# A change to a kernel

A Trainium2 kernel in Tile. Each change is traced through the code before it is run; then its result is given, and at the end why.

## The inputs

From the reference program:

~~~python
D_MODEL = 1024
BATCH = 1
SEQ = 1024
DEPTH = 1
D_MIX = D_MODEL
MLA_HEADS = 4
MLA_NOPE = 128
MLA_ROPE = 64
MLA_V = 128
MLA_WIDTH = MLA_HEADS * MLA_V
Q_LORA = 256
KV_LORA = 128
ROPE_THETA = 10000.0
Q_BLOCK = 128
RW_HEAD = 64
RW_WIDTH = D_MIX - MLA_WIDTH
RW_HEADS = RW_WIDTH // RW_HEAD
W_LORA = 64
A_LORA = 64
RW_GN_EPS = 64e-5
NORM_EPS = 1e-6
MLA_COLS = Q_LORA + KV_LORA + MLA_ROPE
RW_SHIFT_COLS = 3 * RW_WIDTH + W_LORA + A_LORA
GATE_COLS = D_MIX
D_IN = MLA_COLS + RW_SHIFT_COLS + GATE_COLS
kernel_name = 'hymba_mla_rwkv7_sandwich'
_first_inputs = setup_inputs
_narrow_inputs = setup_inputs
~~~

The reference program's inputs, by name, type and shape:

~~~text
x: float32 [1, 1024, 1024]
positions: int32 [1, 1024]
norm_pre_g: float32 [1, 1024]
w_in: float32 [1, 1024, 3136]
mla_q_norm_g: float32 [1, 256]
mla_w_uq: float32 [1, 256, 768]
mla_kv_norm_g: float32 [1, 128]
mla_w_ukv: float32 [1, 128, 1024]
rw_mu: float32 [1, 1664]
rw_w0: float32 [1, 512]
rw_w2: float32 [1, 64, 512]
rw_a0: float32 [1, 512]
rw_a2: float32 [1, 64, 512]
rw_k_k: float32 [1, 512]
rw_k_a: float32 [1, 512]
rw_r_k: float32 [1, 8, 64]
rw_ln_g: float32 [1, 512]
rw_ln_b: float32 [1, 512]
w_out: float32 [1, 1024, 1024]
norm_post_g: float32 [1, 1024]
~~~

## The kernel

This version passes the check below.

~~~python
import contextlib
import math
import concourse.bass as bass
import concourse.tile as tile
from concourse import mybir
F32 = mybir.dt.float32
F32R = mybir.dt.float32r
BF16 = mybir.dt.bfloat16
I32 = mybir.dt.int32
AF = mybir.ActivationFunctionType
ALU = mybir.AluOpType
AX = mybir.AxisListType
PSUM = bass.MemoryType.PSUM
DRAM = bass.MemoryType.DRAM
T = 1024
D = 1024
HALF = 512
CH = 64
NCH = HALF // CH
CO_R, CO_K, CO_V, CO_X, CO_Z = 448, 960, 1472, 1984, 2112
EPS = 1e-6
GN_EPS = 64e-5
LAM = math.exp(-0.5)
SCALE = 192 ** -0.5
V_MU_R, V_MU_K, V_MU_V, V_MU_X = 0, 4, 8, 12
V_W0, V_A0, V_KK, V_KA, V_RK, V_LG, V_LB = 13, 17, 21, 25, 29, 33, 37
V_PRE, V_QG, V_KVG = 41, 49, 51
NV = 52
C_ID, C_MA, C_CA, C_BO, C_CE, C_IF = 0, 128, 256, 384, 512, 640
NC_ = 672
TWO_PI_PARTS = (6.28125, 0.001934051513671875, 1.2552365660667419e-06, 1.5893254712295857e-08)
def hymba_layer(tc, *args):
    with tc.block(name="layer", schedule_with_timeline_sim=True):
        layer(tc, *args)
def layer(tc, x, pos, w_in, w_out, w_uq, w_ukv, vecs, w2, a2, consts, post_g, out):
    nc = tc.nc
    V, S, G, PE, SP = nc.vector, nc.scalar, nc.gpsimd, nc.tensor, nc.sync
    uid = [0]
    def alloc(pool, shape, tag, dt=F32, bufs=None):
        uid[0] += 1
        kw = {} if bufs is None else {"bufs": bufs}
        return pool.tile(list(shape), dt, tag=tag, name=f"{tag}_{uid[0]}", **kw)
    def rstd(ss, scale):
        G.tensor_scalar(ss, ss, scale, EPS, ALU.mult, ALU.add)
        return G.tensor_tensor(ss, ss, mhalf[:, 0:ss.shape[-1]], ALU.pow)
    def bc(ap, shape):
        return ap.to_broadcast(list(shape))
    with tc.tile_pool(name="sb", bufs=1) as cp, \
            tc.tile_pool(name="psum", bufs=2, space=PSUM) as PP, \
            tc.tile_pool(name="dr", bufs=1, space=DRAM) as dp:
        def pj(shape=(128, 512)):
            return alloc(PP, shape, "pj", bufs=4)
        def wk(shape=(128, 512)):
            return alloc(PP, shape, "wk", bufs=2)
        def chp(shape=(128, 512)):
            return alloc(PP, shape, "ch", bufs=2)
        cst = alloc(cp, (128, NC_), "cst")
        vec = alloc(cp, (128, NV), "vec")
        def load_x(t):
            xh = [alloc(cp, (128, 512), tag) for tag in (("v", "sq"), ("sg", "cs"), ("a", "k"), ("kf", "r"))[t % 4]]
            for i in range(2):
                SP.dma_start(xh[i], x[t * 128:(t + 1) * 128, i * 512:(i + 1) * 512])
            return xh
        xs = {t: load_x(t) for t in range(2)}
        SP.dma_start(cst, consts)
        SP.dma_start(vec, vecs)
        ident = cst[:, C_ID:C_ID + 128]
        maskA = cst[:, C_MA:C_MA + 128]
        causal = cst[:, C_CA:C_CA + 128]
        bones = cst[:, C_BO:C_BO + 128]
        center = cst[:, C_CE:C_CE + 128]
        invf = cst[:, C_IF:C_IF + 32]
        epst = alloc(cp, (128, 2), "epst")
        V.memset(epst[:, 0:1], EPS)
        V.memset(epst[:, 1:2], GN_EPS)
        scmask = alloc(cp, (128, NCH * 65), "scmask", BF16)
        G.memset(scmask, 1.0)
        G.memset(scmask[:, 0::65], 0.0)
        mhalf = alloc(cp, (128, 2), "mhalf")
        V.memset(mhalf, -0.5)
        omm = alloc(cp, (128, 13), "omm")
        V.tensor_scalar(omm, vec[:, 0:13], -1.0, 1.0, ALU.mult, ALU.add)
        oka = alloc(cp, (128, 4), "oka")
        V.tensor_scalar(oka, vec[:, V_KA:V_KA + 4], -0.5, 1.0, ALU.mult, ALU.add)
        hka = alloc(cp, (128, 4), "hka")
        V.tensor_scalar_mul(hka, vec[:, V_KA:V_KA + 4], 0.5)
        nkk = alloc(cp, (128, 4), "nkk")
        V.tensor_scalar_mul(nkk, vec[:, V_KK:V_KK + 4], -0.5)
        hwa = alloc(cp, (128, 8), "hwa")
        V.tensor_scalar_mul(hwa, vec[:, V_W0:V_W0 + 8], 0.5)
        hln = vec[:, V_LG:V_LG + 8]
        plast = alloc(cp, (128, 13), "plast")
        V.memset(plast, 0.0)
        id2 = alloc(cp, (128, 64), "id2")
        for r in (slice(0, 64), slice(64, 128)):
            G.tensor_copy(id2[r], ident[r, r])
        Sst = alloc(cp, (128, 4, 64), "Sst")
        V.memset(Sst, 0.0)
        zs = alloc(dp, (D, T), "zs")
        yrw = alloc(dp, (HALF, T), "yrw")
        cTd = alloc(dp, (2, 128, 2, 3, HALF), "cTd")
        bvd = alloc(dp, (2, 4, 128, HALF), "bvd")
        krd = alloc(dp, (2, 128, 4, 64), "krd")
        E = locals()
        ops = recurrence(tc, E)
        ops.update(attention(tc, E))
        done = {}
        for op in " ".join(PROGRAM).split():
            name = op.rstrip("0123456789")
            with contextlib.ExitStack() as stack:
                for first in BEHIND.get(op, "").split():
                    for ins in done[first]:
                        stack.enter_context(tc.issue_after(ins.ins))
                done[op] = ops[name](*(int(i) for i in op[len(name):]))
PROGRAM = (
    "A0 X0 Z00 P00 E00 B Z01 P01 E01 Z02 P02 E02 P03 E03 I0 M0 Z03 Z04 Z05 Y06 A1 F0 C0 N00 G00 N01 G01 T0 X1",
    "P10 Z10 E10 Z11 P11 E11 Z12 P12 E12 P13 E13 I1 F1 C1 N10 G10 N11 G11 M1 Z13 T1 W Z14 Z15 Z16 Z17 U K J Q0",
    "Q1 Q2 Q3 S",
)
BEHIND = {"X0": "A0", "F0": "A1", "Z11": "C0", "K": "F1", "S": "U", "B": "E00"}
def recurrence(tc, E):
    nc = tc.nc
    V, S, G, PE, SP = nc.vector, nc.scalar, nc.gpsimd, nc.tensor, nc.sync
    alloc, bc = E["alloc"], E["bc"]
    vec, omm, oka, hka, nkk, hwa, hln, plast, Sst = (
        E[k] for k in ("vec", "omm", "oka", "hka", "nkk", "hwa", "hln", "plast", "Sst"))
    ident, maskA, bones, center, scmask, id2 = (E[k] for k in ("ident", "maskA", "bones", "center", "scmask", "id2"))
    epst, x, w_in, w2, a2 = (E[k] for k in ("epst", "x", "w_in", "w2", "a2"))
    zs, yrw, cTd, krd, bvd = (E[k] for k in ("zs", "yrw", "cTd", "krd", "bvd"))
    P1, pj, wk, chp = E["cp"], E["pj"], E["wk"], E["chp"]
    def col(c):
        return vec[:, c:c + 1]
    ev = (slice(0, 64), slice(64, 128))
    le = [(l, e) for l in range(2) for e in range(2)]
    uH = alloc(P1, (128, 8, HALF), "uH", F32R)
    uL = alloc(P1, (128, 8, HALF), "uL", F32R)
    def stage_a(h):
        first = None
        for pr in range(2):
            xs = []
            for q in range(2):
                t = h * 4 + pr * 2 + q
                xh = E["xs"].pop(t, None) or E["load_x"](t)
                ss = alloc(P1, (128, 2), "ss1", bufs=4)
                for i in range(2):
                    junk = alloc(P1, (128, 512), "q", BF16)
                    S.activation(junk, xh[i], AF.Square, accum_out=ss[:, i:i + 1])
                G.tensor_tensor(ss[:, 0:1], ss[:, 0:1], ss[:, 1:2], ALU.add)
                norm = E["rstd"](ss[:, 0:1], 1.0 / D)
                for i in range(2):
                    if h:
                        S.activation(xh[i], xh[i], AF.Copy, scale=ss[:, 0:1])
                    else:
                        V.tensor_scalar(xh[i], xh[i], ss[:, 0:1], 1.0, ALU.mult, ALU.mult)
                xs.append(xh)
            for k2 in range(4):
                ps = pj((128, 2, 256))
                for kk in range(2):
                    kb = k2 * 2 + kk
                    for q in range(2):
                        turned = PE.transpose(ps[:, kk, q * 128:(q + 1) * 128], xs[q][kb // 4][:, (kb % 4) * 128:(kb % 4 + 1) * 128], ident)
                for kk in range(2):
                    kb = k2 * 2 + kk
                    sl = slice(pr * 256, pr * 256 + 256)
                    S.activation(uH[:, kb, sl], ps[:, kk], AF.Copy, scale=col(V_PRE + kb))
                    V.scalar_tensor_tensor(uL[:, kb, sl], ps[:, kk], col(V_PRE + kb),
                                           uH[:, kb, sl].bitcast(F32), ALU.mult, ALU.subtract)
            first = first or turned
        return norm, first
    keys = [None]
    def load_w(src, shape):
        wf = alloc(P1, shape, "wf", bufs=3)
        SP.dma_start(wf, src)
        w_ = alloc(P1, (shape[0], 2) + shape[1:], "w", F32R, bufs=2)
        wh, wl = w_[:, 0], w_[:, 1]
        S.copy(wh, wf)
        n = shape[1]
        for i in range(0, n, max(1, n // 4)):
            sl = slice(i, i + max(1, n // 4))
            if shape[2] > 256:
                for j in range(0, shape[2], 224):
                    js = slice(j, j + 224)
                    G.tensor_tensor(wl[:, sl, js], wf[:, sl, js], wh[:, sl, js].bitcast(F32), ALU.subtract)
            else:
                G.tensor_tensor(wl[:, sl], wf[:, sl], wh[:, sl].bitcast(F32), ALU.subtract)
        return wh, wl
    def proj(c0):
        wh, wl = load_w(w_in[:, c0:c0 + 128].rearrange("(k p) n -> p k n", p=128), (128, 8, 128))
        ps = pj()
        n = 0
        for kb in range(8):
            for w_, u_ in ((wh, uH), (wh, uL), (wl, uH)):
                keys[0] = PE.matmul(ps, w_[:, kb], u_[:, kb], start=(n == 0), stop=(n == 23))
                n += 1
        return ps
    def shifted(ps, vi, tag, bufs):
        o = alloc(P1, (128, 512), tag, bufs=bufs)
        S.activation(o, ps, AF.Copy, scale=omm[:, vi:vi + 1])
        V.scalar_tensor_tensor(o[:, 1:512], ps[:, 0:511], col(vi), o[:, 1:512], ALU.mult, ALU.add)
        S.activation(o[:, 0:1], plast[:, vi:vi + 1], AF.Identity, bias=o[:, 0:1], scale=col(vi))
        S.copy(plast[:, vi:vi + 1], ps[:, 511:512])
        return o
    def lora_load():
        lorat = alloc(P1, (128, 4, 512), "lora", F32R)
        lora.update(w=(lorat[:, 0], lorat[:, 1]), a=(lorat[:, 2], lorat[:, 3]))
        for nm, src in (("w", w2), ("a", a2)):
            wf = alloc(P1, (128, 512), "wf", bufs=3)
            SP.dma_start(wf[0:64], src)
            SP.dma_start(wf[64:128], src)
            wh, wl = lora[nm]
            G.tensor_scalar(wh, wf, 1.0, 1.0, ALU.mult, ALU.mult)
            G.tensor_tensor(wl, wf, wh.bitcast(F32), ALU.subtract)
    def lora_in(h):
        px = shifted(proj(CO_X), V_MU_X, "v", 1)
        th = alloc(P1, (128, 512), "sq")
        S.activation(th[0:64], px[0:64], AF.Tanh)
        xw = alloc(P1, (128, 512), "xw", F32R)
        xa = alloc(P1, (128, 512), "xa", F32R)
        V.tensor_copy(xw[0:64], th[0:64])
        V.tensor_tensor(xw[64:128], th[0:64], xw[0:64].bitcast(F32), ALU.subtract)
        V.tensor_copy(xa[64:128], px[64:128])
        V.tensor_tensor(xa[0:64], px[64:128], xa[64:128].bitcast(F32), ALU.subtract)
        xx[h] = xw, xa
    def lora_mm(nm, xx, cb):
        wh, wl = lora[nm]
        ps = pj()
        PE.matmul(ps, wh[:, cb * 128:(cb + 1) * 128], xx, start=True, stop=False)
        PE.matmul(ps, wl[:, cb * 128:(cb + 1) * 128], xx, start=False, stop=True)
        return ps
    def half_tiles(h):
        AB = alloc(P1, (128, 2, 2, NCH, 128), "AB")
        gs = [dict(
            LS=alloc(P1, (128, 2, NCH, 2, 128), "LS", bufs=2),
            BK=alloc(P1, (128, 2, NCH, 2, 64), "BK", bufs=2),
            AB=AB[:, :, g],
            SV=alloc(P1, (128, NCH, 2, 2, 64), "SV", bufs=2),
        ) for g in range(2)]
        return dict(
            g=gs, AB=AB,
            Dg=alloc(P1, (128, 4, NCH), "Dg", bufs=2),
            sa=alloc(E["dp"], (2, 2, 2, 2, NCH, 32, 32), f"sa{h}"),
        )
    def prep(h, xx, cb, gt):
        LS, Dg = gt["g"][cb // 2]["LS"][:, cb % 2], gt["Dg"][:, cb]
        xw, xa = xx
        pk = proj(CO_K + cb * 128) if (h, cb) == (0, 0) else None
        if pk is not None:
            stack = tc.issue_after(keys[0].ins)
        else:
            stack = contextlib.nullcontext()
        with stack:
            pw = lora_mm("w", xw, cb)
        sg = alloc(P1, (128, NCH, 65), "sg")
        G.memset(sg[:, :, 0:1], 0.0)
        S.activation(sg[:, :, 1:65], pw.rearrange("p (c t) -> p c t", t=64), AF.Tanh, bias=hwa[:, cb:cb + 1], scale=0.5)
        G.tensor_scalar(sg[:, :, 1:65], sg[:, :, 1:65], 0.5, 0.5, ALU.mult, ALU.add)
        pa = lora_mm("a", xa, cb)
        a = alloc(P1, (128, 512), "a")
        S.activation(a, pa, AF.Tanh, bias=hwa[:, 4 + cb:5 + cb], scale=0.5)
        cs = alloc(P1, (128, NCH, 65), "cs")
        V.tensor_tensor_scan(cs.rearrange("p c t -> p (c t)"), scmask, sg.rearrange("p c t -> p (c t)"),
                             0.0, ALU.mult, ALU.add)
        Ed = sg
        S.activation(Ed, cs, AF.Exp, scale=-LAM)
        Ei = cs[:, :, 1:65]
        S.activation(Ei, Ei, AF.Exp, scale=LAM)
        V.tensor_copy(Dg, Ed[:, :, 64])
        k = shifted(proj(CO_K + cb * 128) if pk is None else pk, V_MU_K + cb, "k", 1)
        sq = alloc(P1, (128, 512), "sq")
        S.activation(sq, k, AF.Square, scale=col(V_KK + cb))
        kf = alloc(P1, (128, 512), "kf")
        G.tensor_scalar(kf, a, hka[:, cb:cb + 1], oka[:, cb:cb + 1], ALU.mult, ALU.add)
        V.tensor_tensor(kf, k, kf, ALU.mult)
        aE = a
        V.scalar_tensor_tensor(aE.rearrange("p (c t) -> p c t", t=64), a.rearrange("p (c t) -> p c t", t=64), 1.0, Ei,
                               ALU.add, ALU.mult)
        pl = alloc(P1, (128, NCH, 3, 64), "pl")
        k3 = k.rearrange("p (c t) -> p c t", t=64)
        V.scalar_tensor_tensor(pl[:, :, 1], k3, nkk[:, cb:cb + 1], aE.rearrange("p (c t) -> p c t", t=64),
                               ALU.mult, ALU.mult)
        kf3 = kf.rearrange("p (c t) -> p c t", t=64)
        V.tensor_tensor(pl[0:64, :, 2], kf3[0:64], Ei[0:64], ALU.mult)
        V.tensor_tensor(pl[64:128, :, 0], kf3[64:128], Ei[64:128], ALU.mult)
        for e in range(2):
            r = slice(e * 64, e * 64 + 64)
            V.scalar_tensor_tensor(LS[r, :, e, 0:64], k3[r], vec[r, V_KK + cb:V_KK + cb + 1], Ed[r, :, 0:64],
                                   ALU.mult, ALU.mult)
        rr = shifted(proj(CO_R + cb * 128), V_MU_R + cb, "r", 1)
        r3 = rr.rearrange("p (c t) -> p c t", t=64)
        for e in range(2):
            r = slice(e * 64, e * 64 + 64)
            V.tensor_tensor(LS[r, :, e, 64:128], r3[r], Ed[r, :, 1:65], ALU.mult)
        rk = alloc(P1, (128, 512), "q")
        V.scalar_tensor_tensor(rk, rr, col(V_RK + cb), kf, ALU.mult, ALU.mult)
        pss = (wk if (h, cb) == (1, 0) else chp)((128, 4, 2))
        for w_ in range(4):
            PE.matmul(pss[:, w_], sq[:, w_ * 128:(w_ + 1) * 128], bones[:, 0::64], start=True, stop=True)
        rt = alloc(P1, (128, 4, 2), "rt", bufs=2)
        V.tensor_scalar_max(rt, pss, 1e-24)
        V.reciprocal(rt, rt)
        rn = alloc(P1, (128, NCH), "rn", bufs=2)
        for e in range(2):
            for i in range(2):
                S.copy(rn[e * 64:e * 64 + 64, i::2], rt[i * 64:i * 64 + 64, :, e])
        rs = alloc(P1, (128, NCH, 2), "rs", bufs=2)
        G.memset(rs, 1.0)
        G.tensor_copy(rs[0:64, :, 0], rn[0:64])
        G.tensor_copy(rs[64:128, :, 1], rn[64:128])
        mks = []
        for c4 in range(0, NCH, 4):
            mk = alloc(P1, (128, 4, 128), "st", bufs=2)
            for ci in range(4):
                S.activation(mk[:, ci], maskA, AF.Copy, scale=rn[:, c4 + ci:c4 + ci + 1])
            mks.append(mk)
        v = shifted(proj(CO_V + cb * 128), V_MU_V + cb, "v", 1)
        return dict(rs=rs, mks=mks, rk=rk, v=v, pl=pl)
    def units(h, cb, gt, made):
        l = cb % 2
        LS, BK, AB = (gt["g"][cb // 2][k][:, l] for k in ("LS", "BK", "AB"))
        SV, Dg = gt["g"][cb // 2]["SV"][:, :, :, l], gt["Dg"][:, cb]
        rs, mks, rk, v, pl = (made[k] for k in ("rs", "mks", "rk", "v", "pl"))
        pairs = []
        for c4 in range(0, NCH, 4):
            mk = mks[c4 // 4]
            pE = [wk((128, 4, 128)) for _ in range(2)]
            with tc.manual_schedule(engines={PE.engine}):
                for ci in range(4):
                    for e in range(2):
                        pair = PE.matmul(pE[e][:, ci], pl[ev[e], c4 + ci, 1 - e:3 - e].rearrange("p a b -> p (a b)"),
                                  LS[ev[e], c4 + ci, e, :], start=True, stop=True)
            pairs.append(pair)
            for e in range(2):
                r, o = slice(e * 64, e * 64 + 64), slice(64 - e * 64, 128 - e * 64)
                V.tensor_tensor(AB[r, c4:c4 + 4], pE[e][r], mk[r], ALU.mult)
                V.tensor_tensor(LS[o, c4:c4 + 4, e, :], pE[e][o],
                                bc(maskA[o].unsqueeze(1), (64, 4, 128)), ALU.mult)
        dD = alloc(P1, (128, NCH, 64), "r")
        G.tensor_tensor(dD, bc(id2.unsqueeze(1), (128, NCH, 64)), bc(Dg.unsqueeze(2), (128, NCH, 64)), ALU.mult)
        pB = [wk((128, NCH, 64)) for _ in range(2)]
        with tc.manual_schedule(engines={PE.engine}):
            for c in range(NCH):
                for e in range(2):
                    turned = PE.matmul(pB[e][:, c], pl[ev[e], c, 1 - e:3 - e].rearrange("p a b -> p (a b)"), dD[ev[e], c],
                                       start=True, stop=True)
        for e in range(2):
            V.tensor_tensor(BK[:, :, e], pB[e], bc(rs[:, :, e:e + 1], (128, NCH, 64)), ALU.mult)
        for e in range(2):
            for b in range(2):
                p0 = e * 64 + b * 32
                SP.dma_start(gt["sa"][e, b, l, cb // 2].rearrange("c j t -> j c t"),
                             AB[p0:p0 + 32, :, b * 32:b * 32 + 32])
        pb = pj()
        with tc.issue_after(pairs[0].ins) if (h, cb) == (0, 0) else contextlib.nullcontext():
            PE.matmul(pb, bones, rk, start=True, stop=True)
        bv = alloc(P1, (128, 512), "st", bufs=2)
        end = V.tensor_tensor(bv, pb, v, ALU.mult)
        SP.dma_start(bvd[h, cb], bv)
        pv = chp((128, 4, 128))
        for w_ in range(4):
            PE.matmul(pv[:, w_], v[:, w_ * 128:(w_ + 1) * 128], center, start=True, stop=True)
        S.copy(SV[64:128, 0::2, 0, :], pv[0:64, :, 0:64])
        V.tensor_copy(SV[64:128, 1::2, 0, :], pv[64:128, :, 0:64])
        S.copy(SV[0:64, 0::2, 1, :], pv[0:64, :, 64:128])
        V.tensor_copy(SV[0:64, 1::2, 1, :], pv[64:128, :, 64:128])
        return (end,)
    def inverse(h, gt):
        sa = gt["sa"]
        sx = alloc(E["dp"], (2, 2, 2, 2, NCH, 32, 32), f"sx{h}")
        st = alloc(E["dp"], (2, 2, 2, 2, NCH, 32, 32), f"st{h}")
        rows = "e b l g c i j -> (e b l g c) i j"
        XA = alloc(P1, (128, 2, 1024), "XA")
        X = XA[:, 0].rearrange("p (i c) -> p i c", c=32)
        At = XA[:, 1].rearrange("p (i c) -> p i c", c=32)
        SP.dma_start(At, sa.rearrange(rows))
        G.memset(XA[:, 0], 0.0)
        G.memset(XA[:, 0, 0::33], 1.0)
        for j in range(31):
            n, w = 31 - j, j + 1
            tmp = alloc(P1, (128, 256), "tmp")
            t3 = tmp[:, 0:n * w].rearrange("p (n w) -> p n w", w=w)
            V.tensor_tensor(t3, bc(At[:, j, j + 1:32].unsqueeze(2), (128, n, w)),
                            bc(X[:, j, 0:w].unsqueeze(1), (128, n, w)), ALU.mult)
            V.tensor_tensor(X[:, j + 1:32, 0:w], X[:, j + 1:32, 0:w], t3, ALU.add)
        V.tensor_copy(At, X.rearrange("p i c -> p c i"))
        SP.dma_start(sx.rearrange(rows), X)
        SP.dma_start(st.rearrange(rows), At)
        FX = alloc(P1, (128, 2048), "XA")
        X1 = FX[:, 0:1024].rearrange("p (l g c j) -> p l g c j", l=2, g=2, j=32)
        X2T, F = (FX[:, o:o + 512].rearrange("p (g c j) -> p g c j", g=2, j=32) for o in (1024, 1536))
        for e in range(2):
            SP.dma_start(X1[e * 64:e * 64 + 32].rearrange("p l g c j -> p (l g c) j"),
                         sx[e, 0].rearrange("l g c i j -> i (l g c) j"))
        for e, l in ((0, 0), (1, 0), (0, 1), (1, 1)):
            q = (e * 2 + l) * 32
            SP.dma_start(X2T[q:q + 32].rearrange("p g c j -> p (g c) j"), st[e, 1, l].rearrange("g c i j -> i (g c) j"))
        for b in range(2):
            for e in range(2):
                p0 = e * 64 + b * 32
                SP.dma_start(gt["AB"][p0:p0 + 32, :, :, :, b * 32:b * 32 + 32].rearrange("p l g c j -> p (l g c) j"),
                             st[e, b].rearrange("l g c i j -> i (l g c) j"))
        gt["XF"] = X1, X2T, F
    def finish(h, gt):
        X1, X2T, F = gt["XF"]
        for g in range(2):
            AB = gt["g"][g]["AB"]
            pF = chp((128, NCH, 32))
            for c in range(NCH):
                for l, e in le:
                    q = (e * 2 + l) * 32
                    r = slice(e * 64, e * 64 + 32)
                    PE.matmul(pF[q:q + 32, c], AB[r, l, c, 32:64], X1[r, l, g, c], start=True, stop=True)
            V.tensor_copy(F[:, g], pF)
            for l in range(2):
                pG = chp((128, NCH, 32))
                for c in range(NCH):
                    for e in range(2):
                        q = slice((e * 2 + l) * 32, (e * 2 + l) * 32 + 32)
                        PE.matmul(pG[e * 64:e * 64 + 32, c], F[q, g, c], X2T[q, g, c], start=True, stop=True)
                ends = (V.tensor_copy(AB[0:32, l, :, 32:64], pG[0:32]), S.copy(AB[64:96, l, :, 32:64], pG[64:96]))
        return ends
    def chain(h, gt):
        for g in range(2):
            for e in range(2):
                G.tensor_copy(gt["g"][g]["SV"][ev[e], 0, e], Sst[ev[e], 2 * g:2 * g + 2])
        parts = [tuple(gt["g"][g][k] for k in ("LS", "BK", "AB", "SV")) +
                 (Sst[:, 2 * g:2 * g + 2], gt["Dg"][:, 2 * g:2 * g + 2]) for g in range(2)]
        for c in range(NCH):
            pY = wk((128, 2, 2, 64))
            pcs = [chp((128, 3, 2, 64)) for _ in range(2)]
            Rs = [alloc(P1, (128, 2, 64), "Rs", bufs=2) for _ in range(2)]
            SD = [alloc(P1, (128, 2, 64), "SD", bufs=2) for _ in range(2)]
            for (LS, BK, AB, SV, St, Dg), pc, R_, D_ in zip(parts, pcs, Rs, SD):
                for l, e in le:
                    PE.matmul(pc[ev[e], 0, l], LS[:, l, c, e, 0:64], SV[:, c, e, l], start=(l == 0), stop=False,
                              skip_group_check=True)
                S.copy(R_, pc[:, 0])
                for e in range(2):
                    G.tensor_tensor(D_[ev[e]], SV[ev[e], c, e], bc(Dg[ev[e], :, c:c + 1], (64, 2, 64)), ALU.mult)
            for g, (LS, BK, AB, SV, St, Dg) in enumerate(parts):
                for l, e in le:
                    PE.matmul(pY[ev[e], g, l], LS[:, l, c, e, 64:128], SV[:, c, e, l], start=(g == 0 and l == 0), stop=False,
                              skip_group_check=True)
            for (LS, BK, AB, SV, St, Dg), pc, R_ in zip(parts, pcs, Rs):
                for l, e in le:
                    PE.matmul(pc[ev[e], 1, l], AB[ev[e], l, c, 0:64], R_[ev[e], l], start=False, stop=False,
                              skip_group_check=True)
                S.copy(SV[ev[0], c, 0], pc[ev[0], 1])
                V.tensor_copy(SV[ev[1], c, 1], pc[ev[1], 1])
            for (LS, BK, AB, SV, St, Dg), pc, D_ in zip(parts, pcs, SD):
                for l, e in le:
                    PE.matmul(pc[ev[e], 2, l], BK[:, l, c, e], SV[:, c, e, l], start=False, stop=True, skip_group_check=True)
                for e in range(2):
                    dst = SV[ev[e], c + 1, e] if c + 1 < NCH else St[ev[e]]
                    V.tensor_tensor(dst, pc[ev[e], 2], D_[ev[e]], ALU.add)
            for g, (LS, BK, AB, SV, St, Dg) in enumerate(parts):
                for l, e in le:
                    end = PE.matmul(pY[ev[e], g, l], AB[ev[e], l, c, 64:128], SV[ev[e], c, e, l], start=False,
                                    stop=True, skip_group_check=True)
            for g in range(2):
                S.copy(parts[g][3][:, c, 0], pY[:, g])
        return (end,)
    def group_norm(h, g, gt):
        y, sq = gt["g"][g]["SV"][:, :, 0], gt["g"][g]["SV"][:, :, 1]
        ss = alloc(P1, (128, NCH, 2), "gss", bufs=2)
        for c4 in range(0, NCH, 4):
            cs = slice(c4, c4 + 4)
            S.activation(sq[:, cs], y[:, cs], AF.Square)
            V.tensor_reduce(ss[:, cs], sq[:, cs], axis=AX.X, op=ALU.add)
        G.tensor_scalar(ss, ss, 1.0 / 64, GN_EPS, ALU.mult, ALU.add)
        G.tensor_tensor(ss, ss, bc(E["mhalf"][:, 0:1].unsqueeze(2), (128, NCH, 2)), ALU.pow)
        for c4 in range(0, NCH, 4):
            cs = slice(c4, c4 + 4)
            V.tensor_tensor(y[:, cs], y[:, cs], bc(ss[:, cs].unsqueeze(3), (128, 4, 2, 64)), ALU.mult)
        for l in range(2):
            for e in range(2):
                SP.dma_start(sq[ev[l], :, e], bvd[h, 2 * g + l, ev[e]].rearrange("p (c t) -> p c t", t=64))
    def outputs(h, g, gt):
        SV = gt["g"][g]["SV"]
        pT = [chp((128, NCH, 64)) for _ in range(2)]
        with tc.manual_schedule(engines={PE.engine}):
            for c in range(NCH):
                for e in range(2):
                    PE.transpose(pT[e][:, c], SV[ev[e], c, 0].rearrange("p l v -> p (l v)"), ident[ev[e], ev[e]])
        for e in range(2):
            o = SV[:, :, 1, e]
            V.scalar_tensor_tensor(o, pT[e], hln[:, 2 * g + e:2 * g + e + 1], o, ALU.mult, ALU.add)
            b = (2 * g + e) * 128
            SP.dma_start(yrw[b:b + 128, h * HALF:(h + 1) * HALF].rearrange("p (c t) -> p c t", t=64), o)
    def mla_in(h):
        pss = [pj((128, 448)) for _ in range(4)]
        for k2 in range(4):
            wh, wl = load_w(w_in[k2 * 256:(k2 + 1) * 256, 0:448].rearrange("(k p) n -> p k n", p=128), (128, 2, 448))
            for t in range(4):
                tk = slice(t * 128, (t + 1) * 128)
                for kk in range(2):
                    kb = k2 * 2 + kk
                    PE.matmul(pss[t], uH[:, kb, tk], wh[:, kk], start=(kb == 0), stop=False, skip_group_check=True)
                    PE.matmul(pss[t], uH[:, kb, tk], wl[:, kk], start=False, stop=False, skip_group_check=True)
                    PE.matmul(pss[t], uL[:, kb, tk], wh[:, kk], start=False, stop=(kb == 7), skip_group_check=True)
        cqs = []
        for t in range(4):
            cq = alloc(P1, (128, 384), "cq", bufs=4)
            kr = alloc(P1, (128, 64), "kr", bufs=2)
            ss = alloc(P1, (128, 2), "mss", bufs=4)
            junk = alloc(P1, (128, 1024), "q", BF16)
            S.activation(junk[:, 0:256], pss[t][:, 0:256], AF.Square, accum_out=ss[:, 0:1])
            S.activation(junk[:, 256:384], pss[t][:, 256:384], AF.Square, accum_out=ss[:, 1:2])
            S.copy(kr, pss[t][:, 384:448])
            S.copy(cq, pss[t][:, 0:384])
            SP.dma_start(krd[h, :, t], kr)
            G.tensor_scalar(ss[:, 0:1], ss[:, 0:1], 0.5, 1.0, ALU.mult, ALU.mult)
            E["rstd"](ss, 1.0 / 128)
            cqs.append((cq, ss))
        return cqs
    def mla_tail(h, cqs):
        for t, (cq, ss) in enumerate(cqs):
            S.activation(cq[:, 0:256], cq[:, 0:256], AF.Copy, scale=ss[:, 0:1])
            S.activation(cq[:, 256:384], cq[:, 256:384], AF.Copy, scale=ss[:, 1:2])
            ps = pj((128, 3, 128))
            for b in range(3):
                PE.transpose(ps[:, b], cq[:, b * 128:(b + 1) * 128], ident)
            cT = cq.rearrange("p (b t) -> p b t", t=128)
            cL = alloc(P1, (128, 3, 128), (("xw", "xa", "q", "st"), ("kf", "r", "sq", "v"))[h][t], bufs=2 if (h, t) == (0, 3) else None)
            S.copy(cT.bitcast(F32R), ps)
            V.tensor_tensor(cL.bitcast(F32R), ps, cT, ALU.subtract)
            tk = slice(t * 128, (t + 1) * 128)
            SP.dma_start(cTd[h, :, 0, :, tk], cT)
            SP.dma_start(cTd[h, :, 1, :, tk], cL)
    def zgate(h, b0, b1):
        for b in range(b0, b1):
            ps = proj(CO_Z + b * 128)
            zt = alloc(P1, (128, 512), "st", bufs=2)
            S.activation(zt, ps, AF.Silu)
            SP.dma_start(zs[b * 128:(b + 1) * 128, h * HALF:(h + 1) * HALF], zt)
    def zgate2(h, b0):
        ws = [load_w(w_in[:, CO_Z + b * 128:CO_Z + b * 128 + 128].rearrange("(k p) n -> p k n", p=128), (128, 8, 128))
              for b in (b0, b0 + 1)]
        pss = [pj(), pj()]
        for i in range(2):
            tk = slice(i * 256, i * 256 + 256)
            for (wh, wl), ps in zip(ws, pss):
                n = 0
                for kb in range(8):
                    for w_, u_ in ((wh, uH), (wh, uL), (wl, uH)):
                        PE.matmul(ps[:, tk], w_[:, kb], u_[:, kb, tk], start=(n == 0), stop=(n == 23))
                        n += 1
        for b, ps in zip((b0, b0 + 1), pss):
            zt = alloc(P1, (128, 512), "st", bufs=2)
            S.activation(zt, ps, AF.Silu)
            SP.dma_start(zs[b * 128:(b + 1) * 128, h * HALF:(h + 1) * HALF], zt)
    lora, xx, gts, cqs, made = {}, {}, {}, {}, {}
    def op_a(h):
        return stage_a(h)
    def op_x(h):
        if h == 0:
            lora_load()
        lora_in(h)
    def op_p(h, cb):
        if cb == 0:
            gts[h] = half_tiles(h)
        made[h, cb] = prep(h, xx[h], cb, gts[h])
    def op_e(h, cb):
        return units(h, cb, gts[h], made[h, cb])
    def op_m(h):
        cqs[h] = mla_in(h)
    return {
        "A": op_a, "X": op_x, "P": op_p, "M": op_m, "T": lambda h: mla_tail(h, cqs[h]),
        "E": op_e, "I": lambda h: inverse(h, gts[h]), "F": lambda h: finish(h, gts[h]), "C": lambda h: chain(h, gts[h]),
        "N": lambda h, g: group_norm(h, g, gts[h]), "G": lambda h, g: outputs(h, g, gts[h]), "Z": lambda h, b: zgate(h, b, b + 1),
        "Y": zgate2,
    }
def attention(tc, E):
    nc = tc.nc
    V, S, G, PE, SP = nc.vector, nc.scalar, nc.gpsimd, nc.tensor, nc.sync
    alloc, bc = E["alloc"], E["bc"]
    hln, epst, ident, causal, invf, vec = (E[k] for k in ("hln", "epst", "ident", "causal", "invf", "vec"))
    x, pos, w_out, w_uq, w_ukv, post_g, out = (E[k] for k in ("x", "pos", "w_out", "w_uq", "w_ukv", "post_g", "out"))
    zs, yrw, cTd, krd = (E[k] for k in ("zs", "yrw", "cTd", "krd"))
    P2, pj, wk, chp = E["cp"], E["pj"], E["wk"], E["chp"]
    def split(dst_h, dst_l, src, eng_h=None, eng_l=None):
        if eng_h is S:
            S.copy(dst_h, src)
        else:
            G.tensor_scalar(dst_h, src, 1.0, 1.0, ALU.mult, ALU.mult)
        (eng_l or V).tensor_tensor(dst_l, src, dst_h.bitcast(F32), ALU.subtract)
    def scaled(dst_h, dst_l, src, c):
        G.tensor_scalar(src, src, vec[:, c:c + 1], 1.0, ALU.mult, ALU.mult)
        S.copy(dst_h, src)
        G.tensor_tensor(dst_l, src, dst_h.bitcast(F32), ALU.subtract)
    identr = causalr = sint = cost = None
    cqH = cqL = ckH = ckL = uqH = uqL = ukH = ukL = krT = None
    def op_b():
        nonlocal identr, causalr, sint, cost
        identr = alloc(P2, (128, 128), "identr", F32R)
        causalr = alloc(P2, (128, 128), "causalr", F32R)
        S.copy(identr, ident)
        S.copy(causalr, causal)
        posi = alloc(P2, (128, 8), "posi", I32)
        SP.dma_start(posi, pos)
        posf = alloc(P2, (128, 8), "posf")
        V.tensor_copy(posf, posi)
        tab = alloc(P2, (128, 2, 8, 32), "tab")
        ak = alloc(P2, (128, 2, 8, 32), "XA")
        ang, kq = ak[:, 0], ak[:, 1]
        sint, cost = tab[:, 0], tab[:, 1]
        for t in range(8):
            V.tensor_scalar_mul(ang[:, t], invf, posf[:, t:t + 1])
        MAGIC = 12582912.0
        V.tensor_scalar_mul(kq, ang, 1.0 / (2 * math.pi))
        V.tensor_scalar_add(kq, kq, MAGIC)
        V.tensor_scalar_add(kq, kq, -MAGIC)
        for part in TWO_PI_PARTS:
            V.scalar_tensor_tensor(ang, kq, -part, ang, ALU.mult, ALU.add)
        def wrap(dst, src, off):
            V.tensor_scalar_add(dst, src, off)
            V.tensor_scalar(kq, dst, math.pi, -2 * math.pi, ALU.is_gt, ALU.mult)
            V.tensor_tensor(dst, dst, kq, ALU.add)
            V.tensor_scalar(kq, dst, -math.pi, 2 * math.pi, ALU.is_lt, ALU.mult)
            V.tensor_tensor(dst, dst, kq, ALU.add)
            V.tensor_scalar(dst, dst, 3.1415925, -3.1415925, ALU.min, ALU.max)
            S.activation(dst, dst, AF.Sin)
        wrap(sint, ang, 0.0)
        wrap(cost, ang, math.pi / 2)
    def op_w():
        nonlocal uqH, uqL
        uqH = alloc(P2, (128, 2, 768), "pl", F32R)
        uqL = alloc(P2, (128, 2, 768), "lora", F32R)
        for kb in range(2):
            for i in range(2):
                sl = slice(i * 384, (i + 1) * 384)
                wf = alloc(P2, (128, 384), "cq", bufs=4)
                SP.dma_start(wf, w_uq[kb * 128:(kb + 1) * 128, sl])
                scaled(uqH[:, kb, sl], uqL[:, kb, sl], wf, V_QG + kb)
    def op_u():
        nonlocal cqH, cqL, ckH, ckL, ukH, ukL
        cqt = alloc(P2, (128, 2, 2, T), "uH", F32R)
        kvt = alloc(P2, (128, 4, T), "uL", F32R)
        cqH, cqL, ckH, ckL, ukH, ukL = cqt[:, 0], cqt[:, 1], kvt[:, 0], kvt[:, 1], kvt[:, 2], kvt[:, 3]
        for h in range(2):
            sl = slice(h * HALF, (h + 1) * HALF)
            for p_, (c_, k_) in enumerate(((cqH, ckH), (cqL, ckL))):
                G.dma_start(c_[:, :, sl], cTd[h, :, p_, 0:2])
                G.dma_start(k_[:, sl], cTd[h, :, p_, 2])
        for i in range(4):
            sl = slice(i * 256, (i + 1) * 256)
            wf = alloc(P2, (128, 256), "cq", bufs=4)
            end = SP.dma_start(wf, w_ukv[:, sl])
            scaled(ukH[:, sl], ukL[:, sl], wf, V_KVG)
        return (end,)
    def op_k():
        nonlocal krT
        krt = alloc(P2, (128, 8, 64), "a")
        for h in range(2):
            SP.dma_start(krt[:, h * 4:h * 4 + 4], krd[h])
        kro = alloc(P2, (128, 8, 64), "k")
        rope(kro, krt, cost, sint)
        kh = alloc(P2, (128, 8, 64), "kf")
        krT = alloc(P2, (128, 2, T), "XA", F32R)
        S.copy(kh.bitcast(F32R), kro)
        V.tensor_tensor(kro, kro, kh, ALU.subtract)
        for p_, src in enumerate((kh, kro)):
            for t4 in range(2):
                ps = pj((64, 512))
                for t in range(4):
                    PE.transpose(ps[:, t * 128:(t + 1) * 128], src[:, t4 * 4 + t], ident)
                S.copy(krT[0:64, p_, t4 * 512:(t4 + 1) * 512], ps)
                V.tensor_copy(krT[64:128, p_, t4 * 512:(t4 + 1) * 512], ps)
    def rope(dst, src, cs, sn):
        tt = alloc(P2, (128, 512), "xw")
        t1, t2 = (tt[:, i * 256:i * 256 + 256] for i in range(2))
        if len(src.shape) == 4:
            t1, t2 = (t_.rearrange("p (u h c) -> p u h c", u=src.shape[1], c=32) for t_ in (t1, t2))
        else:
            t1, t2 = (t_.rearrange("p (h c) -> p h c", c=32) for t_ in (t1, t2))
        for d0, s0, s1, op in ((0, 0, 32, ALU.subtract), (32, 32, 0, ALU.add)):
            V.tensor_tensor(t1, src[..., s0:s0 + 32], cs, ALU.mult)
            V.tensor_tensor(t2, src[..., s1:s1 + 32], sn, ALU.mult)
            V.tensor_tensor(dst[..., d0:d0 + 32], t1, t2, op)
    qrT = {}
    def op_q(t2):
        uqr_h = uqH.rearrange("p k (h c) -> p k h c", c=192)
        uqr_l = uqL.rearrange("p k (h c) -> p k h c", c=192)
        ps = pj((128, 2, 4, 64))
        for u in range(2):
            t = t2 * 2 + u
            tk = slice(t * 128, (t + 1) * 128)
            n = 0
            for kb in range(2):
                for l_, r_ in ((cqH, uqr_h), (cqH, uqr_l), (cqL, uqr_h)):
                    PE.matmul(ps[:, u], l_[:, kb, tk], r_[:, kb, :, 128:192], start=(n == 0), stop=(n == 5))
                    n += 1
        if t2 == 0:
            for hd, tags in enumerate((("a", "sq"), ("k", "sg"), ("kf", "r"), ("cs", "v"))):
                qrT[hd] = [alloc(P2, (128, 512), tag, F32R) for tag in tags]
        qo = alloc(P2, (128, 8, 64), "xa")
        cs_, sn_ = (bc(x_[:, t2 * 2:t2 * 2 + 2].unsqueeze(2), (128, 2, 4, 32)) for x_ in (cost, sint))
        rope(qo.rearrange("p (u h) c -> p u h c", h=4), ps, cs_, sn_)
        qs = alloc(P2, (128, 8, 2, 64), "wf", bufs=3)
        S.activation(qs[:, :, 0].bitcast(F32R), qo, AF.Copy, scale=-SCALE)
        V.scalar_tensor_tensor(qs[:, :, 1], qo, -SCALE, qs[:, :, 0], ALU.mult, ALU.subtract)
        for u in range(2):
            pt = pj((128, 4, 128))
            t = t2 * 2 + u
            for hd in range(4):
                PE.transpose(pt[:, hd], qs[:, u * 4 + hd].rearrange("p d c -> p (d c)"), ident)
            for hd in range(4):
                S.copy(qrT[hd][t // 4][:, (t % 4) * 128:(t % 4) * 128 + 128], pt[:, hd])
    yT = []
    def project(hd):
        if hd % 2:
            qk = alloc(P2, (128, 2, 2, T), "LS", F32R, bufs=2)
            qT, kT = qk[:, 0], qk[:, 1]
        else:
            qT, kT = (alloc(P2, (128, 2, T), "w", F32R, bufs=2) for _ in range(2))
        c0 = hd * 192
        for t2 in range(2):
            sl = slice(t2 * 512, (t2 + 1) * 512)
            ps = pj()
            n = 0
            for kb in range(2):
                for l_, r_ in ((uqH, cqH), (uqH, cqL), (uqL, cqH)):
                    PE.matmul(ps, l_[:, kb, c0:c0 + 128], r_[:, kb, sl], start=(n == 0), stop=(n == 5))
                    n += 1
            S.activation(qT[:, 0, sl], ps, AF.Copy, scale=-SCALE)
            V.scalar_tensor_tensor(qT[:, 1, sl], ps, -SCALE, qT[:, 0, sl].bitcast(F32), ALU.mult, ALU.subtract)
            ps = pj()
            k0 = hd * 256
            for n, (l_, r_) in enumerate(((ukH, ckH), (ukH, ckL), (ukL, ckH))):
                PE.matmul(ps, l_[:, k0:k0 + 128], r_[:, sl], start=(n == 0), stop=(n == 2))
            S.copy(kT[:, 0, sl], ps)
            V.tensor_tensor(kT[:, 1, sl], ps, kT[:, 0, sl].bitcast(F32), ALU.subtract)
        return qT, kT
    vts = {}
    def values(hd):
        vt = alloc(P2, (128, 2, 2, 8, 128), "LS", F32R, bufs=2)
        for e in range(2):
            vts[hd + e] = vt[:, e, 0], vt[:, e, 1]
        vH, vL = (u_.rearrange("p (h c) -> p h c", c=256)[:, hd:hd + 2, 128:256] for u_ in (ukH, ukL))
        for t2 in range(4):
            ps = pj((128, 2, 2, 128))
            for t in range(2):
                tk = slice(t2 * 256 + t * 128, t2 * 256 + (t + 1) * 128)
                for n, (l_, r_) in enumerate(((ckH, vH), (ckH, vL), (ckL, vH))):
                    PE.matmul(ps[:, t], l_[:, tk], r_, start=(n == 0), stop=(n == 2))
            for e in range(2):
                hi, lo = (v_[:, t2 * 2:t2 * 2 + 2] for v_ in vts[hd + e])
                S.copy(hi, ps[:, :, e])
                V.tensor_tensor(lo, ps[:, :, e], hi.bitcast(F32), ALU.subtract)
    def scores(hd, i, qkv):
        qT, kT = qkv
        e = (i + 1) * 128
        tk = slice(i * 128, e)
        qr = qrT[hd][i // 4][:, (i % 4) * 128:(i % 4) * 128 + 128]
        mx = alloc(P2, (128, 2), "mx", bufs=4)
        sm = alloc(P2, (128, 2), "sm", bufs=4)
        parts = []
        for n5, b0 in enumerate(range(0, e, 512)):
            b1 = min(e, b0 + 512)
            ks = slice(b0, b1)
            sc = pj()
            parts.append((sc, b0, b1))
            s_ = sc[:, 0:b1 - b0]
            for n, (l_, r_) in enumerate((
                    (qT[:, 0, tk], kT[:, 0, ks]), (qT[:, 0, tk], kT[:, 1, ks]), (qT[:, 1, tk], kT[:, 0, ks]),
                    (qr, krT[:, 0, ks]), (qr, krT[:, 1, ks]))):
                PE.matmul(s_, l_, r_, start=(n == 0), stop=(n == 4 and b1 < e))
            if b1 == e:
                PE.matmul(sc[:, e - 128 - b0:e - b0], identr, causalr, start=False, stop=True)
            V.tensor_reduce(mx[:, n5:n5 + 1], s_, axis=AX.X, op=ALU.min)
        if len(parts) > 1:
            V.tensor_tensor(mx[:, 0:1], mx[:, 0:1], mx[:, 1:2], ALU.min)
        pr = alloc(P2, (128, T), "wf", bufs=3)
        for n5, (sc, b0, b1) in enumerate(parts):
            S.activation(pr[:, b0:b1], sc[:, 0:b1 - b0], AF.Exp, bias=mx[:, 0:1], scale=-1.0, accum_out=sm[:, n5:n5 + 1])
        if len(parts) > 1:
            V.tensor_tensor(sm[:, 0:1], sm[:, 0:1], sm[:, 1:2], ALU.add)
        V.reciprocal(sm[:, 0:1], sm[:, 0:1])
        G.tensor_scalar(pr[:, 0:e], pr[:, 0:e], sm[:, 0:1], 1.0, ALU.mult, ALU.mult)
        return pr
    def turn(i, pr, PH, PL):
        for b0 in range(0, i + 1, 4):
            nb = min(4, i + 1 - b0)
            pt = wk((128, 4, 128))
            for j in range(nb):
                PE.transpose(pt[:, j], pr[:, (b0 + j) * 128:(b0 + j + 1) * 128], ident)
            o = slice((i % 2) * 128, (i % 2) * 128 + 128)
            S.copy(PH[:, b0:b0 + nb, o], pt[:, 0:nb])
            V.tensor_tensor(PL[:, b0:b0 + nb, o], pt[:, 0:nb], PH[:, b0:b0 + nb, o].bitcast(F32), ALU.subtract)
    def mix(hd, g, vt, PH, PL):
        py = chp((128, 256))
        nk = 2 * g + 2
        for j in range(nk):
            o = slice(128, 256) if j == nk - 1 else slice(0, 256)
            for n, (l_, r_) in enumerate(((vt[0][:, j], PH[:, j, o]), (vt[0][:, j], PL[:, j, o]), (vt[1][:, j], PH[:, j, o]))):
                PE.matmul(py[:, o], l_, r_, start=(j == 0 and n == 0), stop=(j == nk - 1 and n == 2),
                          skip_group_check=True)
        zt = alloc(P2, (128, 256), "st", bufs=2)
        tk = slice(g * 256, (g + 1) * 256)
        SP.dma_start(zt, zs[hd * 128:(hd + 1) * 128, tk])
        if not yT:
            yT.extend(alloc(P2, (128, 2, T), "SV", bufs=2) for _ in range(2))
        V.tensor_tensor(yT[hd // 2][:, hd % 2, tk], py, zt, ALU.mult)
    wo = {}
    def load_wo(kb0, n, tag, bufs, *engs):
        w_ = alloc(P2, (128, n, 2, D), tag, F32R, bufs=bufs)
        for kk in range(n):
            kb = kb0 + kk
            wf = alloc(P2, (128, D), ("pl", "lora")[kb % 2])
            SP.dma_start(wf, w_out[kb * 128:kb * 128 + 128])
            for i in range(2):
                sl = slice(i * 512, (i + 1) * 512)
                split(w_[:, kk, 0, sl], w_[:, kk, 1, sl], wf[:, sl], S, engs[i])
            wo[kb] = (w_[:, kk, 0], w_[:, kk, 1])
    lows = []
    def rw_in(t):
        tk = slice(t * 128, (t + 1) * 128)
        yw = alloc(P2, (128, 4, 128), ("q", "k")[t % 2])
        SP.dma_start(yw, yrw[:, tk].rearrange("(c p) t -> p c t", p=128))
        zw = alloc(P2, (128, 4, 128), ("xw", "xa")[t % 2])
        SP.dma_start(zw, zs[HALF:, tk].rearrange("(c p) t -> p c t", p=128))
        for cb in range(4):
            V.scalar_tensor_tensor(yw[:, cb], yw[:, cb], hln[:, 4 + cb:5 + cb], zw[:, cb], ALU.add, ALU.mult)
        w_ = lows[0][:, t % 2, 0:4].rearrange("p a (b c) -> p (a b c)", c=128).rearrange("p (a b c) -> p a b c", a=2, c=128)
        split(w_[:, 0], w_[:, 1], yw, S, G)
        return w_
    def mla_part(t):
        w_ = alloc(P2, (128, 2, 4, 128), "BK", F32R, bufs=2)
        for i in range(2):
            hs = slice(i * 2, i * 2 + 2)
            split(w_[:, 0, hs], w_[:, 1, hs], yT[i][:, :, t * 128:t * 128 + 128], S, G)
        return w_
    def out_mm(po, w_, k0):
        for nb in range(2):
            ns = slice(nb * 512, (nb + 1) * 512)
            for k in range(4):
                oH, oL = wo[(4 if k0 == 0 else 0) + k]
                for n, (l_, r_) in enumerate(((w_[:, 0, k], oH), (w_[:, 0, k], oL), (w_[:, 1, k], oH))):
                    PE.matmul(po[nb], l_, r_[:, ns], start=(k0 == 0 and k == 0 and n == 0),
                              stop=(k0 == 4 and k == 3 and n == 2), skip_group_check=True)
    qkv = [None] * 4
    def op_j():
        qkv[0] = project(0)
    def op_s():
        prs, pp = {}, {}
        lows.append(alloc(P2, (128, 2, 8, 256), "AB", F32R))
        D1, D2 = 2, 3
        for n in range(32 + D2):
            if n == 3:
                values(0)
            if n < 32:
                hd, i = divmod(n, 8)
                prs[n] = scores(hd, i, qkv[hd])
                if i == 4 and hd < 3:
                    qkv[hd + 1] = project(hd + 1)
            if 0 <= n - D1 < 32:
                hd, i = divmod(n - D1, 8)
                if i % 2 == 0:
                    pp[hd, i // 2] = (alloc(P2, (128, 8, 256), "BK", F32R, bufs=2),
                                      lows[0][:, i // 2 % 2])
                turn(i, prs.pop(n - D1), *pp[hd, i // 2])
            if 0 <= n - D2 < 32 and (n - D2) % 2:
                hd, i = divmod(n - D2, 8)
                if n - D2 == 17:
                    values(2)
                mix(hd, i // 2, vts[hd], *pp.pop((hd, i // 2)))
            if n == 22:
                load_wo(4, 2, "uH", 1, G, G)
            if n == 25:
                load_wo(6, 2, "uL", 1, G, G)
            if n in (28, 30):
                load_wo(n // 2 - 12, 1, "w", 2, G, G)
        load_wo(0, 2, "LS", 2, V, G)
        last = alloc(P2, (128, 4, D), "LS", bufs=2)
        pg, *rows = (last[:, i] for i in range(4))
        SP.dma_start(pg, post_g.partition_broadcast(128))
        for t in range(8):
            tk = slice(t * 128, (t + 1) * 128)
            po = [pj(), pj()]
            out_mm(po, rw_in(t), 0)
            out_mm(po, mla_part(t), 4)
            xr = alloc(P2, (128, D), "wf", bufs=3)
            SP.dma_start(xr, x[tk, :])
            ss = alloc(P2, (128, 2), "oss", bufs=2)
            o = rows[t % 3]
            for nb in range(2):
                ns = slice(nb * 512, (nb + 1) * 512)
                junk = alloc(P2, (128, 512), "cq", BF16, bufs=4)
                S.activation(junk, po[nb], AF.Square, accum_out=ss[:, nb:nb + 1])
                V.tensor_tensor(o[:, ns], po[nb], pg[:, ns], ALU.mult)
            V.tensor_tensor(ss[:, 0:1], ss[:, 0:1], ss[:, 1:2], ALU.add)
            S.activation(ss[:, 0:1], ss[:, 0:1], AF.Sqrt, bias=epst[:, 0:1], scale=1.0 / D)
            V.reciprocal(ss[:, 0:1], ss[:, 0:1])
            for nb in range(2):
                ns = slice(nb * 512, (nb + 1) * 512)
                V.scalar_tensor_tensor(o[:, ns], o[:, ns], ss[:, 0:1], xr[:, ns], ALU.mult, ALU.add)
                SP.dma_start(out[tk, ns], o[:, ns])
    return {"B": op_b, "W": op_w, "U": op_u, "K": op_k, "J": op_j, "Q": op_q, "S": op_s}
INV_FREQ = [
    1.0, 0.7498942017555237, 0.5623413324356079, 0.4216965138912201, 0.3162277638912201, 0.23713737726211548,
    0.17782793939113617, 0.1333521455526352, 0.10000000149011612, 0.0749894231557846, 0.05623413249850273,
    0.04216964915394783, 0.03162277489900589, 0.023713737726211548, 0.017782794311642647, 0.013335213996469975,
    0.009999999776482582, 0.007498942315578461, 0.005623413249850273, 0.0042169648222625256, 0.003162277629598975,
    0.0023713738191872835, 0.0017782794311642647, 0.0013335214462131262, 0.0010000000474974513, 0.0007498941849917173,
    0.000562341301701963, 0.0004216965171508491, 0.0003162277571391314, 0.00023713737027719617, 0.00017782794020604342,
    0.0001333521504420787]
def _constants():
    import numpy as np
    c = np.zeros((128, NC_), np.float32)
    p = np.arange(128)
    c[:, C_ID:C_ID + 128] = np.eye(128)
    j, t = (p % 64)[:, None], np.arange(64)[None, :]
    c[:, C_MA:C_MA + 64] = j < t
    c[:, C_MA + 64:C_MA + 128] = j <= t
    c[:, C_CA:C_CA + 128] = np.where(p[:, None] >= p[None, :], 0.0, 1e30)
    same = (p[:, None] // 64) == (p[None, :] // 64)
    c[:, C_BO:C_BO + 128] = same
    c[:, C_CE:C_CE + 128] = np.eye(128) - same / 64.0
    c[:, C_IF:C_IF + 32] = np.array(INV_FREQ, np.float32)[None, :]
    return c
def _arrays(inputs):
    import numpy as np
    g = {k: np.asarray(v) for k, v in inputs.items()}
    def cols(v):
        return np.asarray(v).reshape(-1, 128).T
    perm = np.arange(HALF).reshape(2, 2, 2, 64).transpose(0, 2, 1, 3).reshape(-1)
    mu = g["rw_mu"][0]
    w_in, w_out = (np.array(g[k][0]) for k in ("w_in", "w_out"))
    w_in[:, CO_Z + HALF:] = w_in[:, CO_Z + HALF + perm]
    w_out[HALF:] = w_out[HALF + perm]
    vecs = np.concatenate([
        cols(mu[0:512]), cols(mu[512:1024]), cols(mu[1024:1536]), cols(mu[1536:1664]),
        cols(g["rw_w0"][0]), cols(g["rw_a0"][0]), cols(g["rw_k_k"][0]), cols(g["rw_k_a"][0]),
        cols(g["rw_r_k"][0]), cols(g["rw_ln_g"][0][perm]), cols(g["rw_ln_b"][0][perm]),
        cols(g["norm_pre_g"][0]), cols(g["mla_q_norm_g"][0]), cols(g["mla_kv_norm_g"][0])], axis=1)
    return {
        "x": g["x"][0], "pos": g["positions"].reshape(8, 128).T, "w_in": w_in, "w_out": w_out,
        "w_uq": g["mla_w_uq"][0], "w_ukv": g["mla_w_ukv"][0], "vecs": vecs, "w2": g["rw_w2"][0], "a2": g["rw_a2"][0],
        "consts": _constants(), "post_g": g["norm_post_g"][0],
    }
def kernel(**inputs):
    import numpy as _np
    import concourse.bacc as _bacc
    import concourse.tile as _tile
    from concourse import mybir as _mybir
    from concourse.bass_utils import run_bass_kernel_spmd as _run
    nc = _bacc.Bacc("TRN2", target_bir_lowering=False, num_devices=1)
    arrays, args = {}, []
    for name, a in _arrays(inputs).items():
        a = _np.ascontiguousarray(a)
        arrays[f"in_{name}_dram"] = a
        args.append(nc.dram_tensor(f"in_{name}_dram", a.shape, _mybir.dt.from_np(a.dtype), kind="ExternalInput").ap())
    o = nc.dram_tensor("out_0_dram", (T, D), _mybir.dt.float32, kind="ExternalOutput").ap()
    with _tile.TileContext(nc) as tc:
        hymba_layer(tc, *args, o)
    r = _run(nc, [arrays], core_ids=[0])
    return r.results[0]["out_0_dram"].reshape(1, T, D)
~~~

## The check

Each version is built for the chip and then run in the instruction-level simulator with its race detector on. The run must end, and the outputs must be finite and agree with the reference within bounds. A version can fail by a data race, a semaphore race, a deadlock, NaN or inf, wrong values, a read of memory that it has not written, or a refusal by the build. The simulator fills memory that was never written with NaN and refuses most reads of bytes that still belong to an earlier tile. Tile gives a tile its slot at its first write; tiles of one tag take their slots in the order in which the code first writes them, while other ready work may be reordered; a deadlock over slots is found when the kernel is built.

## Change 1, to the kernel above

~~~diff
--- before.py
+++ after.py
@@ -401,22 +401,23 @@
         gt["XF"] = X1, X2T, F
     def finish(h, gt):
         X1, X2T, F = gt["XF"]
+        pF = chp((128, 2, NCH, 32))
         for g in range(2):
-            AB = gt["g"][g]["AB"]
-            pF = chp((128, NCH, 32))
             for c in range(NCH):
                 for l, e in le:
                     q = (e * 2 + l) * 32
                     r = slice(e * 64, e * 64 + 32)
-                    PE.matmul(pF[q:q + 32, c], AB[r, l, c, 32:64], X1[r, l, g, c], start=True, stop=True)
-            V.tensor_copy(F[:, g], pF)
+                    PE.matmul(pF[q:q + 32, g, c], gt["g"][g]["AB"][r, l, c, 32:64], X1[r, l, g, c], start=True, stop=True)
+        V.tensor_copy(F, pF)
+        for g in range(2):
+            AB = gt["g"][g]["AB"]
+            pG = chp((128, 2, NCH, 32))
             for l in range(2):
-                pG = chp((128, NCH, 32))
                 for c in range(NCH):
                     for e in range(2):
                         q = slice((e * 2 + l) * 32, (e * 2 + l) * 32 + 32)
-                        PE.matmul(pG[e * 64:e * 64 + 32, c], F[q, g, c], X2T[q, g, c], start=True, stop=True)
-                ends = (V.tensor_copy(AB[0:32, l, :, 32:64], pG[0:32]), S.copy(AB[64:96, l, :, 32:64], pG[64:96]))
+                        PE.matmul(pG[e * 64:e * 64 + 32, l, c], F[q, g, c], X2T[q, g, c], start=True, stop=True)
+            ends = (V.tensor_copy(AB[0:32, :, :, 32:64], pG[0:32]), S.copy(AB[64:96, :, :, 32:64], pG[64:96]))
         return ends
     def chain(h, gt):
         for g in range(2):
~~~

### Trace

1. One hunk, in `finish`.
- `pF` moves out of the `g` loop and grows from (128, 8, 32) to (128, 2, 8, 32): PSUM tag "ch", `bufs=2`, one allocation instead of two.
- The first matmul writes `pF[q:q + 32, g, c]` and names `gt["g"][g]["AB"]` directly.
- `V.tensor_copy(F, pF)` replaces two copies `F[:, g]` and stands after both `g` trips.
- A second `g` loop holds `pG`, now (128, 2, 8, 32), one per `g` instead of one per (`g`, `l`).
- The second matmul writes `pG[e * 64:e * 64 + 32, l, c]`.
- The `ends` copies leave the `l` loop and write `AB[0:32, :, :, 32:64]` and `AB[64:96, :, :, 32:64]`.

2. Space. Does a grown tile still fit one bank? 2 × 8 × 32 × 4 B = 2048 B per partition, one bank exactly. `pv = chp((128, 4, 128))` under the same tag is already 2048 B. The total stays at pj 4 + wk 2 + ch 2 = 8 banks. No SBUF tile changes size.

3. Slots of tag "ch". Old order of first writes per call: pF0, pG00, pG01, pF1, pG10, pG11. New order: pF, pG0, pG1. Can pG1 wait for a slot that only a later instruction frees? If both slots are free at entry, pF takes one and pG0 the other. pG0's first matmul reads `F[q, g, c]`, so it follows `V.tensor_copy(F, pF)`, which is pF's last reader. pG1 then takes pF's slot. If only one slot were free, pF, pG0 and pG1 could still pass through it one after another, since each is released by copies that need no later "ch" tile. Before F0 the "ch" users are `pss` and `pv` of P03/E03; before F1, those of P13/E13; their readers precede `finish` in the program. After F come `pcs` in `chain`, two per chunk, which read AB and so follow the `ends` copies. No cycle forms.

4. Writes to pF, by hand. `le` = (0,0), (0,1), (1,0), (1,1) as (l, e), giving q = 0, 64, 32, 96 and `r` = 0:32, 64:96, 0:32, 64:96.
- g=0, c=0: columns 0:32, bytes 0–127, all four quadrants.
- g=0, c=7: columns 224:256.
- g=1, c=0: columns 256:288.
- g=1, c=7: columns 480:512, bytes 1920–2047.
That is 64 matmuls covering 128 partitions × 512 columns, so `V.tensor_copy(F, pF)` reads only written elements. Each output is 32 columns inside one bank.

5. Flags on pF. Every matmul has `start=True, stop=True`. The Trainium skill, page "PSUM — Partial Sum Buffer", states that a first matmul clears the written-bits of the bank on its quadrants but leaves the data, still readable by VectorE and ScalarE. The g=1 matmuls therefore clear bits over g=0's columns, and since no matmul here accumulates, g=0's results survive until the copy.

6. Row tiles into one bank on pF. The same page warns that two TensorE writes from different row tiles of one tiling mode into one bank × quadrant collide unless they are synchronised. Row tile 0 (e=0) writes quadrants 0 and 1; row tile 64 (e=1) writes quadrants 2 and 3. Adding the `g` axis changes columns only, so each quadrant still has one row tile for all 64 matmuls. Closed by `q = (e * 2 + l) * 32` with `r = slice(e * 64, e * 64 + 32)`.

7. Shapes of the F copy. `F` is `FX[:, 1536:2048]` viewed as "p (g c j) -> p g c j" with g=2, j=32, so (128, 2, 8, 32), equal to pF. `F[q, g, c]` is read at the same index that `pF[q:q + 32, g, c]` wrote. One PSUM input, fp32 into SBUF, on VectorE: legal.

8. Moved reads of AB. The g=1 pF matmuls now run before g=0's `ends` copies. `gt["g"][g]["AB"]` is `AB[:, :, g]`, so g=0's copies write only the g=0 slice and the g=1 matmuls read only the g=1 slice: disjoint bytes. Within one g, the pF matmul reads `AB[r, l, c, 32:64]` (written by `units`; the `inverse` DMAs touch partitions 0:32 only in columns 0:32) and the `ends` copy overwrites it. The chain pF matmul → F copy → pG matmul → `ends` copy keeps the read first.

9. Writes to pG, by hand. The operands `F[q, g, c]` and `X2T[q, g, c]` start at partition (e·2 + l)·32, which is the row tile.
- l=0, e=0: row tile 0, output partitions 0:32, columns c·32.
- l=0, e=1: row tile 64, output partitions 64:96.
- l=1, e=0: row tile 32, output partitions 0:32, columns 256 + c·32.
- l=1, e=1: row tile 96, output partitions 64:96.
Partitions 0:32 and 64:96 are written over all 512 columns, and only those are read by `pG[0:32]` and `pG[64:96]`.

10. Row tiles into one bank on pG. In the old code `pG = chp(...)` stood inside the `l` loop, so each tile had quadrant 0 written by one row tile and quadrant 2 by one row tile; l=0 and l=1 lay in different tiles, hence in different banks or separated by a release. In the new code both share one tile. Issue order at the boundary: (l=0, c=7, e=0) row 0 → quadrant 0, columns 224:256; (l=0, c=7, e=1) row 64 → quadrant 2; (l=1, c=0, e=0) row 32 → quadrant 0, columns 256:288; (l=1, c=0, e=1) row 96 → quadrant 2. Does anything keep row 0 and row 32 apart in bank × quadrant 0? The removed `ends` copies and the allocation were what stood between the two `l` trips. All inputs (`F`, `X2T`) are ready after the single F copy, so no semaphore falls between them, and the columns are disjoint, so no data dependence exists. Two TensorE instructions get queue order only under Tile. The Trainium skill, page "TensorE: Matmul & The Clock Gate", states that matmuls start and end in program order but that small matmuls on different row groups run concurrently, a few nanoseconds apart; order of completion does not stop overlap. Each matmul has 32 fp32 columns, above the four at which the collision error was measured. Row tiles 0 and 32 write one bank × quadrant unordered, as do 64 and 96.

11. The `ends` copies. `AB[0:32, :, :, 32:64]` is (32, 2, 8, 32), matching `pG[0:32]` with l on axis 1; three free dimensions. VectorE reads quadrant 0 and ScalarE reads quadrant 2, each after all matmuls of the tile. `done["F1"]` still holds two instructions for the `"K": "F1"` edge.

12. Weighing. Space, slots, shapes, coverage and indices close, and the arithmetic is unchanged. The one open fault is step 10, present in both pG tiles of F0 on every schedule, because nothing in the printed lines separates the row tiles. The forecast is a PSUM bank conflict between TensorE writes of `l = 0` and `l = 1` into pG, reported as a data race. A pass would need an added wait between those matmuls that the code does not show.

Verdict before the run: it fails with a data race (chance of passing: 33 in 100).

### Result

The version failed with a data race.

~~~text
PsumBankConflict: PSUM bank conflict (core 0): PE WRITE(ch_346_2160) and the earlier PE WRITE(ch_346_2160) both use PSUM bank 5, partitions 0-31, and nothing orders them: the earlier instruction is PE instruction #979 and engine PE is only synchronized with PE instructions through #948. PSUM collision: two Tensor Engine matmuls from different row tiles (stationary operands at SBUF partitions 0 and 32, tiling mode 32x32) write the same PSUM bank quadrant (partitions 0-31 and 0-31) without ordering. The PE array runs different row tiles of one tiling mode concurrently; on trn2 this is NRT error 1004 (PSUM_COLLISION) at 4 or more fp32 columns per matmul and silently wrong sums at 1-2 columns.
Prior Instruction I-2175 :  PE Matmult out=[dt.float32@ch_346_2160_set+224:[[512, 32], [1, 32]]] in=[dt.float32@XA_268_1547_set+1248:[[2048, 32], [1, 32]], dt.float32@XA_268_1547_set+1760:[[2048, 32], [1, 32]]] start_tensor_calc=True stop_tensor_calc=True tile_size=(32, 32) tile_position=(0, 0) 
Current Instruction I-2177 :  PE Matmult wait:S[DMAHW7_49]>=176 out=[dt.float32@ch_346_2160_set+256:[[512, 32], [1, 32]]] in=[dt.float32@XA_268_1547_set+66560:[[2048, 32], [1, 32]], dt.float32@XA_268_1547_set+67072:[[2048, 32], [1, 32]]] start_tensor_calc=True stop_tensor_calc=True tile_size=(32, 32) tile_position=(32, 0) 
~~~

## Trying a fix

Step 10 found it: in `ch_346_2160`, I-2175 (row 0, offset 224, l=0) and I-2177 (row 32, offset 256, l=1) meet unordered in bank 5, partitions 0-31. Each quadrant needs one row tile per `pG`; grouping `g` instead of `l` supplies this and keeps the merged copies.

~~~diff
--- before.py
+++ after.py
@@ -410,13 +410,12 @@
                     PE.matmul(pF[q:q + 32, g, c], gt["g"][g]["AB"][r, l, c, 32:64], X1[r, l, g, c], start=True, stop=True)
         V.tensor_copy(F, pF)
-        for g in range(2):
-            AB = gt["g"][g]["AB"]
+        for l in range(2):
             pG = chp((128, 2, NCH, 32))
-            for l in range(2):
+            for g in range(2):
                 for c in range(NCH):
                     for e in range(2):
                         q = slice((e * 2 + l) * 32, (e * 2 + l) * 32 + 32)
-                        PE.matmul(pG[e * 64:e * 64 + 32, l, c], F[q, g, c], X2T[q, g, c], start=True, stop=True)
-            ends = (V.tensor_copy(AB[0:32, :, :, 32:64], pG[0:32]), S.copy(AB[64:96, :, :, 32:64], pG[64:96]))
+                        PE.matmul(pG[e * 64:e * 64 + 32, g, c], F[q, g, c], X2T[q, g, c], start=True, stop=True)
+            ends = (V.tensor_copy(gt["AB"][0:32, l, :, :, 32:64], pG[0:32]), S.copy(gt["AB"][64:96, l, :, :, 32:64], pG[64:96]))
         return ends
     def chain(h, gt):
~~~

With `l` fixed, quadrant 0 sees only row tile 32·l and quadrant 2 only 64 + 32·l. The two `l` tiles use different banks, or one bank after its copies release it. `gt["AB"][0:32, l, :, :, 32:64]` is (32, 2, 8, 32), matching `pG[0:32]`. Two `pG` tiles of one bank remain. The main new risk is the altered schedule exposing another fault; coverage, shapes and slot order close. Chance of passing: 88 in 100.

The patched version passed the check.

The run confirms that the row-tile conflict no longer arises and that no other fault shows under the check; the patched version was not run on a chip. The patch cures the fault, as two row tiles no longer share a quadrant of one `pG`. It keeps the single F copy and the merged `ends` copies. It gives up finishing the `g=0` slice of `AB` before the second `pG`.

## Why change 1 failed

Different row tiles of one tiling mode may not write one bank × quadrant unsynchronised: the message states it, and so does the Trainium skill, "PSUM — Partial Sum Buffer". Before the change each `l` had its own `pG`, so the two row tiles wrote different banks, or one bank after the `ends` copies had released it. A chip would be harmed: by that page, overlapping writes of four or more fp32 columns (32 here) raise error 1004 (not run).

The trace in hindsight. The forecast was right. Step 10 decided it and named the reported pair of matmuls.

One sentence of step 10 is false: "All inputs (`F`, `X2T`) are ready after the single F copy, so no semaphore falls between them". `X2T` is filled by four DMAs in `inverse`, and I-2177 carries `wait:S[DMAHW7_49]>=176`, likely for the l=1 slice. That wait orders nothing against I-2175, so the finding stands.

Step 3 also errs where it says that `pcs` "read AB and so follow the `ends` copies": the first matmuls into `pcs` read `LS` and `SV`, and only the matmuls into `pc[ev[e], 1, l]` read `AB`. Its conclusion that no cycle forms is not affected, since the `ends` copies that free the slots need no later "ch" tile.

Step 12's doubt about an added wait is settled: PE was synchronized only through #948, and the earlier write is #979. The second pair, rows 64 and 96, was not reported; the patched version removes it too.

To carry over. When small-matmul outputs are merged into one PSUM tile, list for each output quadrant the start partitions of the operands that write it. Merge along an axis that leaves the row tile fixed, and, within one tiling mode, give each row tile of a quadrant its own tile, unless a wait or an explicit drain orders the writes of the different row tiles.
